# Multi-phase transformer stack with gated-linear, sparse and windowed attention and feed-forward layers

A Trainium2 kernel in Tile, and a series of changes to it. Each change is traced through the code, then its result is given.

The kernel runs a chain of phases over 512 tokens of width 1024, with the residual held in four blocks of 128 tokens and the matmul input held transposed as a high part `xh` and a low part `xl`. `WeightStream` loads weight chunks and splits them the same way, and `mm3` forms each product from three matmuls in PSUM, whose banks carry the tags `a` (four), `b` (two) and `t` (two). `nat_last` closes a phase: for each token block it adds the last product and then calls a list of numbered stages, which normalise the block and prepare the next phase. The attention phases run small units through `pipeline`, which calls each unit's stages at fixed slot offsets and fills the gaps with dense matmul work. Order between engines comes from the dependencies recorded for each tile, and each tag shares a fixed number of buffers.

## The inputs

The reference program's inputs, by name, type and shape:

~~~text
x: float32 [1, 512, 1024]
norm_g: float32 [2, 4, 1024]
ffn_w1: float32 [2, 1024, 4096]
ffn_w2: float32 [2, 4096, 1024]
e_w_in: float32 [1, 1024, 2856]
e_w_out: float32 [1, 1024, 1024]
gla_w_gate: float32 [1, 16, 256]
gla_b_gate: float32 [1, 256]
gla_norm: float32 [1, 4, 128]
nsa_gate_b: float32 [1, 24]
nsa_cmp_pos: float32 [1, 2, 32, 64]
nsa_cmp_w1: float32 [1, 2, 2048, 128]
nsa_cmp_w2: float32 [1, 2, 128, 64]
o_w_in: float32 [1, 1024, 4096]
o_ln_g: float32 [1, 2048]
o_ln_b: float32 [1, 2048]
o_w_s: float32 [1, 8, 128, 128]
o_b_s: float32 [1, 8, 128]
o_w_out: float32 [1, 2048, 1024]
ln0_g_2: float32 [1024]
ln0_b_2: float32 [1024]
w_in_2: float32 [1, 1024, 4352]
b_in_2: float32 [1, 4352]
na_rpb_2: float32 [1, 8, 15, 31]
swa_sink_2: float32 [1, 8]
w_branch_na_2: float32 [1, 512, 1024]
w_branch_swa_2: float32 [1, 512, 1024]
w_out_2: float32 [1, 1024, 1024]
b_out_2: float32 [1, 1024]
ln1_g_2: float32 [1, 1024]
ln1_b_2: float32 [1, 1024]
w_ff1_2: float32 [1, 1024, 4096]
b_ff1_2: float32 [1, 4096]
w_ff2_2: float32 [1, 4096, 1024]
b_ff2_2: float32 [1, 1024]
ln2_g_2: float32 [1, 1024]
ln2_b_2: float32 [1, 1024]
~~~

## The kernel

This version passes the check below. Parts that the changes do not touch are left out, as marked.

~~~python
from contextlib import ExitStack
import numpy as np
import concourse.bass as bass
import concourse.tile as tile
from concourse import mybir
F32 = mybir.dt.float32
F32R = mybir.dt.float32r
BF16 = mybir.dt.bfloat16
I32 = mybir.dt.int32
AF = mybir.ActivationFunctionType
ALU = mybir.AluOpType
AX = mybir.AxisListType.X
PSUM = bass.MemoryType.PSUM
DRAM = bass.MemoryType.DRAM
T = 512
D = 1024
FF = 4096
EPS = 1e-6
LN_EPS = 1e-5
ALPHA = 2.0 ** 0.25
NEG = -1e30
P_BIN, P_BFF1, P_OLG, P_OLB, P_BGATE, P_NG, P_LN, P_END = 0, 34, 66, 82, 98, 100, 132, 164
C_ID, C_CM, C_CADD, C_CMUL, C_RST, C_GLM, C_NAW, C_SWM, C_PERM, C_COS, C_SIN, C_TRIL, C_END = (
# ... lines 24 to 61 left out
class WeightStream:
# ... lines 63 to 69 left out
    def load_upto(self, n):
        while self.loaded < min(n, len(self.specs)):
            i = self.loaded
            _, k, w, pieces, _, _ = self.specs[i]
            r = self.pool.tile([128, k, w], F32, name="wraw", bufs=self.raw_bufs)
# ... lines 75 to 78 left out
    def start_split(self):
# ... lines 80 to 87 left out
        elif len(self.live) < self.bufs:
            wh = self.pool.tile([128, k, w], F32R, name="wh", bufs=self.bufs)
            wl = self.pool.tile([128, k, w], F32R, name="wl", bufs=self.bufs)
# ... lines 91 to 102 left out
    def tick_low(self):
        for f in self.rest:
            f()
        self.rest = []
    def tick_high(self):
        if not self.pending and not self.start_split():
            return
        nc = self.nc
        i, a, n, perm, gain = self.pending.pop(0)
        wh, wl = self.split[i]
        r = self.raw[i]
        if gain is None:
            parts = [slice(a, a + n)]
        else:
            parts = [slice(k, k + 1) for k in range(a, a + n)]
        for p in parts:
            views = [(r[:, p, :], wh[:, p, :], wl[:, p, :])]
            if perm:
                w = r.shape[2] // 2
                views = [[r[:, p, w * g:w * g + w].rearrange("p k (i c) -> p k i c", c=64)]
                         + [t[:, p, :].rearrange("p k (i g c) -> p g k i c", g=2, c=64)[:, g] for t in (wh, wl)]
                         for g in range(2)]
            for src, h, lo in views:
                g = None if gain is None else self.par[:, gain + p.start:gain + p.start + 1]
                if g is None:
                    nc.scalar.activation(h, src, AF.Copy)
                else:
                    nc.scalar.activation(h, src, AF.Copy, scale=g)
                self.rest.append(lambda h=h, lo=lo, src=src, g=g: self.low(h, lo, src, g))
        if not self.pending:
            self.rest.append(lambda: (self.raw.pop(i), self.load_upto(i + 1 + self.raw_bufs)))
# ... lines 134 to 138 left out
    def beat(self):
        if self.paused:
            return
        self.tick()
        if self.started - (1 if self.pending else 0) - self.pos < 3:
            self.tick()
# ... lines 145 to 147 left out
    def take(self, key, pair=False):
# ... lines 149 to 151 left out
        self.live = [c for c in self.live if c >= i - pair]
        while self.started <= i or (self.pending and self.pending[0][0] <= i):
            n = len(self.pending)
            self.tick()
            assert self.pending or n, key
        self.pos += 1
        return self.split.pop(i)
A_ = slice(None)
def t_spec(key, w, c0, n=256, gain=None):
    return (key, 8, n, [(A_, A_, A_, w.rearrange("(k p) c -> p k c", p=128)[:, :, c0:c0 + n])], False, gain)
def n_spec(key, w, r0, c0, perm=False, gain=None):
    return (key, 4, 512, [(A_, A_, A_, w.rearrange("(k p) c -> p k c", p=128)[:, r0 // 128:r0 // 128 + 4, c0:c0 + 512])],
            perm, None if gain is None else gain + r0 // 128)
class Kernel:
    def __init__(self, tc, ins, out, cst, first=0, last=5):
# ... lines 167 to 170 left out
        self.guard, self.row_scale = {}, {}
    def build(self):
        tc, nc = self.tc, self.nc
        with self.ctx as ctx:
            self.fix = ctx.enter_context(tc.tile_pool(name="fix", bufs=1))
            self.wpool = ctx.enter_context(tc.tile_pool(name="wts", bufs=1))
            self.small = ctx.enter_context(tc.tile_pool(name="small", bufs=6))
            self.ps = ctx.enter_context(tc.tile_pool(name="ps", bufs=1, space=PSUM))
            self.dram = ctx.enter_context(tc.tile_pool(name="scratch", bufs=1, space=DRAM))
            ctx.enter_context(tc.manual_schedule())
            self.body()
    def bank(self, tag, shape, dt=F32):
        return self.ps.tile(shape, dt, name="ps_" + tag, bufs={"a": 4, "b": 2, "t": 2}[tag])
# ... lines 184 to 200 left out
    def body(self):
        nc, i = self.nc, self.i
        self.ident = self.fix.tile([128, 128], F32, name="ident")
        self.par = self.fix.tile([128, P_END], F32, name="par")
        self.power = self.fix.tile([128, 1], F32, name="power")
        self.junk = self.fix.tile([128, 1024], BF16, name="junk")
        self.h = self.fix.tile([128, 4, D], F32, name="h")
        self.xh = self.fix.tile([128, 8, T], F32R, name="xh")
        self.xl = self.fix.tile([128, 8, T], F32R, name="xl")
        self.W = WeightStream(nc, self.wpool, self.weight_specs(), self.par)
        tmp = self.fix.tile([128, 4, D], F32, name="acc")
# ... lines 212 to 254 left out
    def params(self):
# ... lines 256 to 261 left out
        self.nc.vector.tensor_copy(ln[:, 1::2], p[:, 1::2])
        self.nc.vector.tensor_scalar(ln[:, 0::2], p[:, 0::2], 1 / ALPHA, None, op0=ALU.mult)
    def bcast(self, pool, name, src, bufs=1, queue=None):
        n = src.shape[0]
        t = pool.tile([128, n], F32, name=name, bufs=bufs)
        (queue or self.nc.gpsimd).dma_start(t, bass.AP(tensor=src.tensor, offset=src.offset, ap=[[0, 128], [1, n]]))
        return t
    def mm3(self, ps, sh, sl, mh, ml, start, stop):
        mm = self.nc.tensor.matmul
        mm(ps, sh, mh, start=start, stop=False)
        mm(ps, sh, ml, start=False, stop=False)
        mm(ps, sl, mh, start=False, stop=stop)
    def split(self, h, lo, src, scale=None, bias=None):
        nc = self.nc
        if scale is None:
            nc.scalar.activation(h, src, AF.Copy)
            if self.defer is not None:
                self.defer.append(lambda: nc.vector.tensor_tensor(lo, src, h.bitcast(F32), op=ALU.subtract))
                return
            nc.vector.tensor_tensor(lo, src, h.bitcast(F32), op=ALU.subtract)
        else:
            nc.scalar.activation(h, src, AF.Copy, scale=scale)
            nc.vector.scalar_tensor_tensor(lo, in0=src, scalar=scale, in1=h.bitcast(F32),
                                           op0=ALU.mult, op1=ALU.subtract)
    def t_step(self, ps, ch, cols, tsl=slice(0, T), k0=0, ks=None):
        wh, wl = ch
        for k in ks or range(wh.shape[1]):
            self.mm3(ps[:, tsl], wh[:, k, cols], wl[:, k, cols], self.xh[:, k0 + k, tsl], self.xl[:, k0 + k, tsl],
                     k0 + k == 0, k0 + k == 7)
            if k % 4 == 3:
                self.W.beat()
    def n_step(self, ps, chs, tb):
        tok = slice(128 * tb, 128 * tb + 128)
        for k in range(8):
            wh, wl = chs[k // 4]
            self.mm3(ps, self.xh[:, k, tok], self.xl[:, k, tok], wh[:, k % 4, :], wl[:, k % 4, :], k == 0, k == 7)
            if k % 4 == 3:
                self.W.beat()
    def t_phase(self, keys, evac, halves=False):
        if halves:
            chs, banks = [], [self.bank("a", [128, T]) for _ in range(4)]
            self.run_tail(1)
            for th in range(2):
                for m in range(4):
                    if th == 0:
                        if m % 2 == 0:
                            chs.append(self.W.take(keys[m // 2], pair=m == 2))
                        else:
                            self.run_tail(1)
                    self.t_step(banks[m], chs[m // 2], slice(128 * (m % 2), 128 * (m % 2) + 128),
                                slice(256 * th, 256 * th + 256))
                    if th == 1:
                        evac(m, banks[m])
                        yield m
            return
        m = 0
        for key in keys:
            ch = self.W.take(key)
            for c in range(ch[0].shape[2] // 128):
                b = self.bank("b", [128, T])
                self.t_step(b, ch, slice(128 * c, 128 * c + 128))
                evac(m, b)
                m += 1
                yield m
    def tiles(self, keys, evac):
        m = 0
        for key in keys:
            ch = self.W.take(key)
            for c in range(ch[0].shape[2] // 128):
                b = self.bank("a", [128, T])
                for half in range(2):
                    self.t_step(b, ch, slice(128 * c, 128 * c + 128), ks=range(4 * half, 4 * half + 4))
                    if half:
                        evac(m, b)
                    yield
                m += 1
    def rstd(self, ss, scale, eps, mul=1.0, keep=None):
        nc, s = self.nc, self.small
        n = ss.shape[1]
        v = s.tile([128, n], F32, name="rs_v")
        r = s.tile([128, n], F32, name=keep or "rs_r", bufs=4 if keep else None)
        e = eps / mul ** 2 if isinstance(eps, float) else eps
        nc.gpsimd.tensor_scalar(v, ss, scale / mul ** 2, e, op0=ALU.mult, op1=ALU.add)
        nc.gpsimd.tensor_tensor(r, v, self.power.to_broadcast([128, n]), op=ALU.pow)
        return r
    def sumsq(self, src):
        ss = self.small.tile([128, 1], F32, name="ss")
        self.nc.scalar.activation(self.junk[:, :src.shape[-1]], src, AF.Square, accum_out=ss)
        return ss
    def ln_stats(self, src, n):
        nc, s = self.nc, self.small
        st = s.tile([128, 4, 6], F32, name="bn_s")
        mv = s.tile([128, 2], F32, name="bn_mv")
# ... lines 355 to 370 left out
    def pre_stages(self, kind, tb):
        nc, h, st = self.nc, self.h[:, tb, :], {}
        def nothing():
            pass
        if kind == "rms":
            def b1():
                st["ss"] = self.sumsq(h)
            def b2():
                r = self.rstd(st["ss"], 1.0 / D, EPS)
                st["d"] = self.small.tile([128, 128], F32, name="diag", bufs=3)
                nc.scalar.activation(st["d"], self.ident, AF.Copy, scale=r)
            return [b1, b2, lambda: self.transpose8(h, tb, st["d"])]
        if kind in ("mlp", "sgu"):
            def b1():
                st["ss"] = self.sumsq(h)
            def b2():
                if kind == "sgu":
                    self.row_scale[tb] = self.rstd(st["ss"], 1.0 / D, EPS, keep="scale")
                    return
                v = self.small.tile([128, 1], F32, name="rs_v")
                g = self.guard[tb] = self.small.tile([128, 1], F32, name="guard", bufs=4)
                nc.gpsimd.tensor_scalar(v, st["ss"], EPS ** 0.5 / D, EPS ** 1.5, op0=ALU.mult, op1=ALU.add)
                nc.gpsimd.tensor_tensor(g, v, v, op=ALU.mult)
            return [b1, b2, lambda: self.transpose8(h, tb)]
        if kind == "ln0":
            def b1():
                st["mv"] = self.ln_stats(h, D)
            def b2():
                self.ln_hat(h, h, st["mv"], ALPHA)
            return [b1, b2, lambda: self.transpose_ln(h, tb, P_LN, self.acc[:, tb, :])]
        return [nothing, nothing, lambda: self.transpose_ln(self.acc[:, tb, :], tb, P_LN + 16, self.h[:, tb, :])]
    def ln_hat(self, dst, src, mv, mul=1.0):
        nc = self.nc
        r = self.rstd(mv[:, 1:2], 1.0, LN_EPS, mul)
        m = self.small.tile([128, 1], F32, name="nmr")
        nc.gpsimd.tensor_scalar(m, mv[:, 0:1], -1.0, None, op0=ALU.mult)
        nc.gpsimd.tensor_tensor(m, m, r, op=ALU.mult)
        nc.scalar.activation(dst, src, AF.Identity, scale=r, bias=m)
    def transpose_ln(self, src, tb, col, buf):
        nc = self.nc
        tok = slice(128 * tb, 128 * tb + 128)
        for g in range(2):
            p = self.bank("t", [128, 4, 128])
            t = buf[:, 512 * g:512 * g + 512].rearrange("p (c t) -> p c t", c=4)
            for c in range(4):
                k = 4 * g + c
                nc.tensor.transpose(p[:, c, :], src[:, 128 * k:128 * k + 128], self.ident)
            for c in range(4):
                k = col + 4 * g + c
                nc.scalar.activation(t[:, c, :], p[:, c, :], AF.Identity, scale=self.par[:, k:k + 1],
                                     bias=self.par[:, k + 8:k + 9])
            self.split(self.xh[:, 4 * g:4 * g + 4, tok], self.xl[:, 4 * g:4 * g + 4, tok], t)
    def start(self, kind):
        st = [self.pre_stages(kind, tb) for tb in range(4)]
        early = self.first > 0
        if early:
            self.params()
            self.acc = self.fix.tile([128, 4, D], F32, name="acc")
# ... lines 429 to 472 left out
    def nat_last(self, kh, kl, keys, acc, post, nxt):
        nc = self.nc
        c0, c1 = self.W.take(keys[0]), self.W.take(keys[1], pair=True)
        st = {}
        def run(tb, n):
            if 0 <= tb < 4 and n < len(st[tb]):
                st[tb][n]()
        for s in range(4):
            if s == 3 and not nxt:
                run(2, 2)
# ... lines 483 to 486 left out
            for ks in (range(0, cut), range(cut, 4)):
                for c, ch in enumerate((c0, c1)):
                    for k in ks:
                        self.mm3(bs[c], kh[:, k, tok], kl[:, k, tok], ch[0][:, k, :], ch[1][:, k, :], k == 0, k == 3)
                if ks.stop == (4 if early else cut):
                    self.defer = []
                    run(s - 1 if early else s - 2, 5)
                    later, self.defer = self.defer, None
                if ks.start + s == 0:
# ... lines 496 to 498 left out
            st[s] = stages + (self.pre_stages(nxt, s) if nxt else [])
            run(s - 1, 4)
            for c in range(2):
                a = acc[:, s, 512 * c:512 * c + 512]
                nc.vector.tensor_tensor(a, a, bs[c], op=ALU.add)
                half(c)
            run(s, 0)
            for f in later or []:
                f()
            self.W.tick_low()
            run(s, 1)
            run(s if nxt or s == 3 else s - 1, 2)
            if s < 3:
                self.W.tick_high()
                self.W.tick_high()
            run(s, 3)
        if nxt in ("mlp", "sgu"):
            self.tail = [lambda: None, lambda: None, lambda: (run(3, 5), run(3, 4))]
            return
        self.tail = [lambda: run(3, 4), lambda: run(2, 5), lambda: run(3, 5)]
    def run_tail(self, n=3):
        for _ in range(n):
            if self.tail:
                self.tail.pop(0)()
        if not self.tail:
            hooks, self.hooks = self.hooks, []
            for f in hooks:
# ... lines 526 to 541 left out
            def a2():
                st["r"] = self.rstd(st["ss"], 1.0 / D, self.guard[tb] if guarded else EPS)
            def b0():
                nc.vector.scalar_tensor_tensor(h, in0=ag, scalar=st["r"], in1=h, op0=ALU.mult, op1=ALU.add)
# ... lines 546 to 550 left out
    def ffn(self, name, nxt, bias, prepare, acc_init):
        nc = self.nc
        got = []
        with self.tc.tile_pool(name="ffn", bufs=2) as pool:
# ... lines 555 to 557 left out
            for p in range(8):
                hh = pool.tile([128, 4, T], F32R, name="hid_h", bufs=1)
                hl = pool.tile([128, 4, T], F32R, name="hid_l", bufs=1)
                def evac(m, ps):
                    r = pool.tile([128, T], F32, name="relu")
# ... lines 563 to 575 left out
                else:
                    self.gained = pool.tile([128, 2, D], F32, name="gained", bufs=1)
# ... lines 578 to 580 left out
    def home(self, pool, name):
        def f():
            t = pool.tile([128, 2, 4, 512], F32R, name=name, bufs=1)
            return t[:, 0], t[:, 1]
# ... lines 585 to 589 left out
    def ffn_rms(self, ph, nxt):
        def prepare(pool):
            self.acc = acc = self.fix.tile([128, 4, D], F32, name="acc")
# ... lines 593 to 597 left out
    def phase5(self, nxt):
        def prepare(pool):
            i = self.i
            self.affine_rows(pool.tile([128, 2, D], F32, name="rows", bufs=1), i["ln1_g_2"][0], i["ln1_b_2"][0],
# ... lines 602 to 606 left out
    def affine_rows(self, t, g, b, bias):
# ... lines 608 to 610 left out
        c = self.bcast(self.fix, "g_post", bias)
        nc.gpsimd.tensor_scalar(t[:, 1, :], t[:, 1, :], ALPHA, None, op0=ALU.mult)
        nc.gpsimd.tensor_tensor(t[:, 1, :], t[:, 1, :], c, op=ALU.add)
        self.rows = t[:, 0, :], t[:, 1, :]
    def affine(self, t, after=None):
        for tb in range(4):
            a = t[:, tb, :]
            self.nc.gpsimd.tensor_tensor(a, a, self.rows[0], op=ALU.mult)
            self.nc.gpsimd.tensor_tensor(a, a, self.rows[1], op=ALU.add)
            if after:
                after(tb, a)
    def ln_post(self, acc, out=None):
        def make(tb):
            nc, st = self.nc, {}
            a = acc[:, tb, :]
            bn = self.small.tile([128, 4, 6], F32, name="bn_s")
            def half(c):
                nc.vector.bn_stats(bn[:, c, :], a[:, 512 * c:512 * c + 512])
            def a1():
                st["mv"] = self.small.tile([128, 2], F32, name="bn_mv")
                nc.vector.bn_aggr(st["mv"], bn[:, :2, :])
            def a2():
                if out is None:
                    self.ln_hat(a, a, st["mv"], ALPHA)
                elif tb < 3:
                    self.ln_hat(a, a, st["mv"])
                    nc.gpsimd.tensor_tensor(a, a, out[0], op=ALU.mult)
                else:
                    st["r"] = self.rstd(st["mv"][:, 1:2], 1.0, LN_EPS)
            def b0():
                if out is None:
                    return
                g, b = out
                if tb < 3:
                    nc.vector.tensor_tensor(a, a, b, op=ALU.add)
                    nc.sync.dma_start(self.out[0][128 * tb:128 * tb + 128, :], a)
                    return
                for c in range(2):
                    x = a[:, 512 * c:512 * c + 512]
                    cs = slice(512 * c, 512 * c + 512)
                    nc.vector.scalar_tensor_tensor(x, in0=x, scalar=st["mv"][:, 0:1], in1=g[:, cs], op0=ALU.subtract,
                                                   op1=ALU.mult)
                    nc.vector.scalar_tensor_tensor(x, in0=x, scalar=st["r"], in1=b[:, cs], op0=ALU.mult, op1=ALU.add)
                    nc.sync.dma_start(self.out[0][128 * tb:128 * tb + 128, cs], x)
            return half, [a1, a2, b0]
        return make
    def specs0(self, s):
# ... lines 658 to 670 left out
        for k in range(2):
            s.append(n_spec(f"e.nq{k}", w, 512 * k, 1552, perm=True, gain=g))
        s.append(t_spec("e.vs", w, 2448, 128, gain=g))
        s.append(t_spec("e.c", w, 2064, gain=g))
# ... lines 675 to 681 left out
    def phase0(self, nxt):
        nc, i = self.nc, self.i
        got = {}
        def prepare():
            self.lin = self.fix.tile([128, 2, 4, 512], F32, name="acc")
            nc.gpsimd.memset(self.lin[:, 1, 0, 0:256], 0.0)
            self.go = self.fix.tile([128, 2, 4, T], F32R, name="h")
            got["g"] = self.bcast(self.fix, "g_post", i["norm_g"][0, 1])
        self.after_tail(prepare)
        self.gates = self.fix.tile([128, 4, 24], F32, name="gates")
        with self.tc.tile_pool(name="mid", bufs=1) as mid:
            self.att = mid.tile([128, 8, T], F32, name="att")
            with self.tc.tile_pool(name="gla", bufs=1) as pool:
                self.gla(pool, mid)
            with self.tc.tile_pool(name="nsa", bufs=1) as pool:
# ... lines 697 to 699 left out
                self.gained = mid.tile([128, 2, D], F32, name="att")
# ... lines 701 to 706 left out
    def gla(self, pool, mid):
        nc, i = self.nc, self.i
        cst = self.cst
        e3, m1 = [mid.tile([128, 2, T], F32, name=f"m{n}") for n in range(2)]
        rst, sg = m1[:, 0, :], m1[:, 1, :]
        glm = pool.tile([128, 128], F32, name="glm")
        nc.sync.dma_start(rst, cst[:, C_RST:C_RST + 512])
        nc.sync.dma_start(glm, cst[:, C_GLM:C_GLM + 128])
        wg = pool.tile([16, 256], F32, name="wg")
# ... lines 716 to 718 left out
        cm = mid.tile([128, 512], F32, name="cm")
        cmask = mid.tile([128, 2, 4, 32], F32, name="cmask")
        pos = mid.tile([32, 128], F32, name="pos")
        w2 = mid.tile([128, 3, 64], F32, name="cw2")
# ... lines 723 to 728 left out
        glr = pool.tile([128, T], F32, name="glr")
        gv = pool.tile([128, 4, 512], F32, name="gv")
        e1 = pool.tile([128, 2, T], F32, name="e1")
        e2 = pool.tile([128, 2, T], F32, name="e2")
        dec = pool.tile([128, 2, 8], F32, name="dec")
        kend = pool.tile([128, 4, 256], F32, name="kend")
        am = [pool.tile([128, 4, 128], F32, name=f"am{n}") for n in range(2)]
        nc.gpsimd.memset(am[0], 0.0)
        nc.gpsimd.memset(am[1], 0.0)
        def gate_logs():
# ... lines 739 to 748 left out
            for m in range(2):
                nc.vector.tensor_tensor(e2[:, m], e2[:, m], e1[:, m], op=ALU.subtract)
                nc.vector.tensor_tensor_scan(e3[:, m], rst, e2[:, m], 0.0, op0=ALU.mult, op1=ALU.add)
            for m in range(2):
                b = e3[:, m].rearrange("p (c t) -> p c t", t=64)
# ... lines 754 to 756 left out
                last = pool.tile([128, 8, 1], F32, name="last", bufs=2)
# ... lines 758 to 760 left out
        def ng_gates():
            p = self.bank("t", [128, 4, 128])
            for tb in range(4):
                nc.tensor.transpose(p[:, tb, :], glr[:, 128 * tb:128 * tb + 128], self.ident)
            g = self.gates
            nc.vector.tensor_tensor(g, p[:, :, 96:120], gb[:, None, :].to_broadcast([128, 4, 24]), op=ALU.add)
            nc.scalar.activation(g, g, AF.Exp, scale=-1.0)
            nc.vector.tensor_scalar(g, g, 1.0, None, op0=ALU.add)
            nc.vector.reciprocal(g, g)
        def v_nat(slot, ps):
            t = pool.tile([128, T], F32, name="vt", bufs=2)
            nc.scalar.activation(t, ps, AF.Copy)
            p = self.bank("t", [128, 4, 128])
            for tb in range(4):
                nc.tensor.transpose(p[:, tb, :], t[:, 128 * tb:128 * tb + 128], self.ident)
            nc.vector.tensor_copy(self.att[:, slot, :], p.rearrange("p a b -> p (a b)"))
        def evac_ab(m, ps):
            if m == 0:
                nc.scalar.activation(glr, ps, AF.Copy)
            elif m < 3:
                nc.scalar.activation(self.att[:, 3 + m, :], ps, AF.Copy)
            else:
                v_nat(7, ps)
        chs = [self.W.take("e.v0"), self.W.take("e.v1", pair=True)]
        for tb in range(4):
            b = self.bank("b", [128, 512])
# ... lines 787 to 827 left out
        def outs(tb):
            ss = self.small.tile([128, 4], F32, name="ss4")
# ... lines 830 to 844 left out
            og = pool.tile([128, 4, 128], F32, name="og", bufs=2)
# ... lines 846 to 875 left out
        def step(n):
            for _ in range(n):
                if work:
                    work.pop(0)()
        banks = [self.bank("a", [128, T]) for _ in range(2)] + [self.bank("b", [128, T]) for _ in range(2)]
        for kk in range(2):
            ch = self.W.take(f"e.nq{kk}")
            for m in range(4):
                self.t_step(banks[m], ch, slice(128 * m, 128 * m + 128), k0=4 * kk)
                if kk == 1:
                    nc.scalar.activation(self.att[:, m, :], banks[m], AF.Copy, scale=0.125)
                step(1)
        for _ in self.t_phase(["e.vs"], lambda m, ps: v_nat(6, ps)):
            step(1)
        self.kc2 = []
        def evac_c(n, ps):
            lo, hi = slice(0, 64), slice(64, 128)
            k = mid.tile([128, 2, T], F32, name=f"m{n}")
# ... lines 894 to 900 left out
        step(len(work))
    def pipeline(self, units, skews, filler=None):
        n = len(units)
        for slot in range(n + max(skews)):
            for s, k in enumerate(skews):
                u = slot - k
                if 0 <= u < n and units[u][s] is not None:
                    units[u][s]()
            if filler:
                filler(slot)
    def nsa(self, pool):
        nc, i, att, kc2 = self.nc, self.i, self.att, self.kc2
        self.no = pool.tile([128, 2, 4, T], F32R, name="no")
        w1 = pool.tile([128, 2, 16, 128], F32, name="cw1")
        self.W.place["e.on0"] = self.home(pool, "cw1")
        cm, cmask, pos, w2 = self.nsa_small
        for n in range(2):
            nc.sync.dma_start(w1[:, n], i["nsa_cmp_w1"][0, n].rearrange("(l p) h -> p l h", p=128))
        post = pool.tile([128, 32], F32, name="post")
        kcm = pool.tile([128, 32], F32, name="kcm")
        vbd = pool.tile([128, 2, 4, 64], F32, name="vbd")
        nc.gpsimd.memset(vbd, 0.0)
        g4 = pool.tile([128, 2, 4, 32], F32, name="cs", bufs=2)
        probs = self.fix.tile([128, 4, 2, T], F32, name="xh")
        xl = self.fix.tile([128, 4, 2, T], F32, name="xl")
        blocks = xl[:, 0:2].rearrange("p n a t -> p n (a t)")
        probs_t = xl[:, 2:4].rearrange("p n a (b t) -> p n a b t", t=128)
        self.acc = self.fix.tile([128, 4, D], F32, name="acc")
# ... lines 929 to 939 left out
        def compress(n):
# ... lines 941 to 943 left out
            hid = pool.tile([62, 128], F32, name="hid")
            nc.scalar.activation(hid, p, AF.Gelu_apprx_tanh)
            cg.append(hid)
        def hidden(n):
            p = self.bank("a", [128, 2, 31])
            nc.tensor.transpose(p, cg[n], self.ident[0:62, 0:62])
            cg[n] = pool.tile([128, 2, 32], F32, name="cg", bufs=2)
# ... lines 951 to 966 left out
        def cmp_unit(n):
            tok = slice(128 * n, 128 * n + 128)
            d = {}
            def s1():
# ... lines 971 to 974 left out
                s = pool.tile([128, 8, 32], F32, name="cs", bufs=2)
                m = self.small.tile([128, 8], F32, name="cmx")
                rs = self.small.tile([128, 8], F32, name="crs")
# ... lines 978 to 991 left out
            def s2():
# ... lines 993 to 995 left out
                pct[n] = pool.tile([128, 2, 128], F32, name="pct", bufs=2)
# ... lines 997 to 1005 left out
        def unit(n, q, br):
            tok, nk = slice(128 * n, 128 * n + 128), 128 * n + 128
            d = {}
            def s1():
                P = probs[:, turn[0] % 4]
                turn[0] += 1
                sm = self.small.tile([128, 2], F32, name="sm")
                for hp in range(2):
# ... lines 1014 to 1016 left out
                    mx = self.small.tile([128, 1], F32, name="mx")
# ... lines 1018 to 1026 left out
            def s2():
                PT = probs_t[:, turn[1] % 2]
# ... lines 1029 to 1079 left out
        fills = (0, 0, 1, 1, 2, 2, 4, 5, 6, 7, 10, 13, 16, 19, 22, 25)
        def filler(slot):
            if slot in fill:
                fill[slot]()
# ... lines 1084 to 1088 left out
        self.h = self.fix.tile([128, 4, D], F32, name="h")
        self.xh = self.fix.tile([128, 8, T], F32R, name="xh")
        self.xl = self.fix.tile([128, 8, T], F32R, name="xl")
# ... lines 1092 to 1114 left out
    def phase4(self, nxt):
        with self.tc.tile_pool(name="gates", bufs=2) as sgp:
            self.attention(nxt, sgp)
    def attention(self, nxt, sgp):
        nc, i, cst = self.nc, self.i, self.cst
        hs = self.dram.tile([T, D], F32, name="h_scr")
        got = {}
        sg = {}
        def gate(m, ps, mp=0):
            t = sgp.tile([128, T], F32, name=f"sg{m // 2}")
# ... lines 1125 to 1127 left out
        with self.tc.tile_pool(name="att2", bufs=1) as pool:
            par8 = pool.tile([128, 34], F32, name="par8")
            nc.vector.tensor_scalar(par8, self.par[:, P_BIN:P_BIN + 34], 0.125, None, op0=ALU.mult)
            cos = pool.tile([128, T], F32, name="G", bufs=4)
            sin = pool.tile([128, T], F32, name="G", bufs=4)
            perm = pool.tile([128, 128], F32, name="Bc", bufs=4)
            swm = pool.tile([128, 384], F32, name="swm")
            nawm = pool.tile([128, 4, 32], F32, name="nawm")
            sink = pool.tile([128, 8], F32, name="sink")
            nsink = pool.tile([128, 8], F32, name="nsink")
            qb = pool.tile([128, 4, T], F32, name="qb")
            kb = pool.tile([128, T], F32, name="kb")
            vb = pool.tile([128, 4, 128], F32, name="vb")
            def prepare():
                vt = pool.tile([128, 7, 512], F32, name="vt")
                self.affine_rows(vt[:, 0:4, :].rearrange("p (n a) b -> p n (a b)", n=2), i["ln0_g_2"], i["ln0_b_2"],
                                 i["b_out_2"][0])
                for t, c in ((cos, C_COS), (sin, C_SIN), (perm, C_PERM), (swm, C_SWM)):
                    nc.gpsimd.dma_start(t, cst[:, c:c + t.shape[1]])
                nc.gpsimd.dma_start(nawm.rearrange("p a b -> p (a b)"), cst[:, C_NAW:C_NAW + 128])
# ... lines 1148 to 1151 left out
                got["vt"] = pool.tile([128, 7, 512], F32, name="vt")
                got["qk"] = self.fix.tile([128, 8, T], F32, name="acc")
                got["no"] = self.fix.tile([128, 2, 4, T], F32R, name="h")
            self.after_tail(prepare)
            def perm_view(ap):
                return ap.rearrange("p (c r w) -> p c r w", c=8, r=8)
            def nat_view(ap):
                return ap.rearrange("p (r c w) -> p c r w", c=8, r=8)
            def evac_n(m, ps):
                bias = self.par[:, P_BIN + m:P_BIN + m + 1]
                if m < 4:
                    nc.scalar.activation(perm_view(got["qk"][:, m, :]), nat_view(ps), AF.Identity, scale=0.125,
                                         bias=par8[:, m:m + 1])
                elif m < 8:
                    nc.scalar.activation(perm_view(got["qk"][:, m, :]), nat_view(ps), AF.Identity, bias=bias)
                else:
                    t = pool.tile([128, T], F32, name="P", bufs=4)
                    nc.scalar.activation(perm_view(t), nat_view(ps), AF.Identity, bias=bias)
                    for c0, n in ((0, 4), (4, 3)):
                        p = self.bank("t", [128, 4, 128])
                        for c in range(n):
                            nc.tensor.transpose(p[:, c, :], t[:, 64 * (c0 + c):64 * (c0 + c) + 128], self.ident)
                        nc.vector.tensor_copy(got["vt"][:, c0:c0 + n, 128 * (m - 8):128 * (m - 8) + 128], p[:, 0:n, :])
            for _ in self.t_phase(["a.n0", "a.n1"], evac_n, halves=True):
                pass
            for _ in self.t_phase([f"a.n{c}" for c in range(2, 6)], lambda m, ps: evac_n(m + 4, ps)):
                pass
            def rope(dst, ps, scale, bias):
                x = pool.tile([128, T], F32, name="P", bufs=4)
                nc.scalar.activation(x, ps, AF.Identity, scale=scale, bias=bias)
                p = self.bank("t", [128, T])
                nc.tensor.matmul(p, perm, x, start=True, stop=True)
                nc.vector.tensor_tensor(dst, p, sin, op=ALU.mult)
                nc.gpsimd.tensor_tensor(x, x, cos, op=ALU.mult)
                nc.vector.tensor_tensor(dst, dst, x, op=ALU.add)
            def evac_kv(m, ps):
                if m == 0:
                    rope(kb, ps, 1.0, self.par[:, P_BIN + 16:P_BIN + 17])
                else:
                    t = pool.tile([128, T], F32, name="P", bufs=4)
                    nc.scalar.activation(t, ps, AF.Identity, bias=self.par[:, P_BIN + 17:P_BIN + 18])
                    p = self.bank("t", [128, 4, 128])
                    for tb in range(4):
                        nc.tensor.transpose(p[:, tb, :], t[:, 128 * tb:128 * tb + 128], self.ident)
                    nc.vector.tensor_copy(vb, p)
            def evac_swa(m, ps):
                if m < 4:
                    rope(qb[:, m, :], ps, 0.125, par8[:, 12 + m:13 + m])
                else:
                    evac_kv(m - 4, ps)
            oacc, G = {}, {}
            def softmax(P, hp, s, add, nk, init, sm):
                mx = self.small.tile([128, 1], F32, name="mx")
                nc.vector.tensor_tensor_reduce(out=P[:, hp, :nk], in0=s, in1=add, scale=-1.0, scalar=init, op0=ALU.add,
                                               op1=ALU.min, accum_out=mx)
                nc.scalar.activation(P[:, hp, :nk], P[:, hp, :nk], AF.Exp, scale=-1.0, bias=mx, accum_out=sm[:, hp:hp + 1])
# ... lines 1208 to 1212 left out
            def na_bias(q):
                for hp in range(2):
                    g = pool.tile([128, 8, 64], F32, name="G", bufs=4)
                    for c in range(2):
                        a = self.rpb[:, :]
                        src = bass.AP(tensor=a.tensor, offset=a.offset + (2 * q + hp) * 1024 + 8 * c,
                                      ap=[[64, 8], [1, 8], [1, 512]])
                        nc.sync.dma_start(g[64 * c:64 * c + 64].rearrange("p a b -> p (a b)"), src)
                    G[q, hp] = g
            def na_unit(q, b):
                c0 = (0, 1, 3, 4)[b]
                cc0 = 8 * c0 - 16 * b + 16
                d = {}
                def s0():
                    if b == 0:
                        na_bias(q)
                    d["B"] = []
                    for hp in range(2):
                        t = pool.tile([128, 256], F32, name="Bc", bufs=4)
                        a = G[q, hp][:, 0, 0:1]
                        src = bass.AP(tensor=a.tensor, offset=a.offset + 448 + 47 - cc0,
                                      ap=[list(a.ap[0]), [-8, 4], [-64, 8], [-1, 8]])
                        m = nawm[:, b, :].rearrange("p (c w) -> p c w", c=4)[:, :, None, :].to_broadcast([128, 4, 8, 8])
                        nc.gpsimd.tensor_tensor(t.rearrange("p (c r w) -> p c r w", c=4, r=8), src, m, op=ALU.add)
                        d["B"].append(t)
                def s1():
                    P = pool.tile([128, 2, 384], F32, name="P", bufs=4)
                    sm = self.small.tile([128, 2], F32, name="sm")
                    qk = got["qk"]
                    for hp in range(2):
                        r = slice(64 * hp, 64 * hp + 64)
                        s = self.bank("a", [128, 256])
                        nc.tensor.matmul(s, qk[r, q, 128 * b:128 * b + 128], qk[r, 4 + q, 64 * c0:64 * c0 + 256],
                                         start=True, stop=True)
                        softmax(P, hp, s, d["B"][hp], 256, 3e38, sm)
                    d["P"] = normalize(P, 256, sm)
                def s2():
                    PT = pool.tile([128, 2, 3, 128], F32, name="PT", bufs=2)
                    p = self.bank("t", [128, 2, 2, 128])
                    for hp in range(2):
                        for k in range(2):
                            nc.tensor.transpose(p[:, hp, k, :], d["P"][:, hp, 128 * k:128 * k + 128], self.ident)
                    if b % 2:
                        nc.scalar.activation(PT[:, :, 0:2, :], p, AF.Copy)
                    else:
                        nc.vector.tensor_copy(PT[:, :, 0:2, :], p)
                    d["PT"] = PT
                def s3():
                    if b == 0:
                        oacc[q] = self.bank("b", [128, T])
                    o = oacc[q]
                    for k in range(2):
                        for hp in range(2):
                            hd = 2 * q + hp
                            nc.tensor.matmul(o[64 * hp:64 * hp + 64, 128 * b:128 * b + 128],
                                             got["vt"][:, c0 + 2 * k, 64 * hd:64 * hd + 64], d["PT"][:, hp, k, :],
                                             start=k == 0, stop=k == 1)
                    if b == 3:
                        no = got["no"]
                        self.split(nat_view(no[:, 0, q, :]), nat_view(no[:, 1, q, :]), perm_view(o))
                return [s0, s1, s2, s3]
            dense = self.tiles(["a.q0", "a.q1", "a.kv"], evac_swa)
            self.pipeline([na_unit(q, b) for q in range(4) for b in range(4)], (0, 1, 3, 4), lambda slot: next(dense, None))
            for _ in dense:
                pass
            so = self.fix.tile([128, 2, 4, T], F32R, name="acc")
            def swa_unit(q, n):
                k0 = max(0, n - 1)
                nb = min(3, n + 1) - k0 + 1
                nk, m0 = 128 * nb, 128 * (k0 - n + 1)
                d = {}
                def s1():
                    P = pool.tile([128, 2, 384], F32, name="P", bufs=4)
                    sm = self.small.tile([128, 2], F32, name="sm")
                    es = self.small.tile([128, 2], F32, name="es")
                    for hp in range(2):
                        r, hd = slice(64 * hp, 64 * hp + 64), q + 4 * hp
                        s = self.bank("a", [128, 384])
                        nc.tensor.matmul(s[:, :nk], qb[r, q, 128 * n:128 * n + 128], kb[r, 128 * k0:128 * k0 + nk],
                                         start=True, stop=True)
                        mx = softmax(P, hp, s[:, :nk], swm[:, m0:m0 + nk], nk, nsink[:, hd:hd + 1], sm)
                        nc.scalar.activation(es[:, hp:hp + 1], sink[:, hd:hd + 1], AF.Exp, bias=mx)
                    nc.vector.tensor_tensor(sm, sm, es, op=ALU.add)
                    d["P"] = normalize(P, nk, sm)
                def s2():
                    PT = pool.tile([128, 2, 3, 128], F32, name="PT", bufs=2)
                    for hp in range(2):
                        p = self.bank("t", [128, 3, 128])
                        for k in range(nb):
                            nc.tensor.transpose(p[:, k, :], d["P"][:, hp, 128 * k:128 * k + 128], self.ident)
                        if hp:
                            nc.scalar.activation(PT[:, hp, :nb, :], p[:, :nb, :], AF.Copy)
                        else:
                            nc.vector.tensor_copy(PT[:, hp, :nb, :], p[:, :nb, :])
                    d["PT"] = PT
                def s3():
                    if n == 0:
                        oacc[q] = self.bank("b", [128, T])
                    o = oacc[q]
                    for k in range(nb):
                        for hp in range(2):
                            nc.tensor.matmul(o[64 * hp:64 * hp + 64, 128 * n:128 * n + 128],
                                             vb[:, k0 + k, 64 * hp:64 * hp + 64], d["PT"][:, hp, k, :],
                                             start=k == 0, stop=k == nb - 1)
                    if n == 3:
                        self.split(so[:, 0, q, :], so[:, 1, q, :], o)
                return [s1, s2, s3]
# ... lines 1320 to 1323 left out
        with self.tc.tile_pool(name="mix", bufs=1) as pool:
            self.W.place["a.o10"] = self.home(pool, "last")
            mh = pool.tile([128, 8, T], F32R, name="mh")
            ml = pool.tile([128, 8, T], F32R, name="ml")
# ... lines 1328 to 1344 left out
            self.acc = acc = self.fix.tile([128, 4, D], F32, name="acc")
            for tb in range(4):
                nc.gpsimd.dma_start(acc[:, tb, :], hs[128 * tb:128 * tb + 128, :])
            self.h = self.fix.tile([128, 4, D], F32, name="h")
# ... lines 1349 to 1351 left out
    def rpb_table(self, buf):
# ... lines 1353 to 1360 left out
        self.rpb = self.dram.tile([8, 1024], F32, name="rpb")
# ... lines 1362 to 1372 left out
    def phase2(self, nxt):
        nc, i = self.nc, self.i
        got = {}
        with self.tc.tile_pool(name="sgu", bufs=1) as pool:
            v = [pool.tile([128, 4, 512], F32, name=f"v{c}") for c in range(4)]
            self.W.place["s.o30"] = lambda: [pool.tile([128, 4, 512], F32R, name=f"v{c}") for c in range(2)]
            wst = pool.tile([128, 8, 128], F32, name="wst")
            bsb = self.bcast(pool, "bsb", i["o_b_s"][0].rearrange("g t -> (g t)"))
            ones = pool.tile([128, 128], F32, name="ones")
            nc.vector.memset(ones, 1.0)
            def prepare():
                raw = self.fix.tile([128, 4, D], F32, name="acc")
# ... lines 1385 to 1391 left out
            st = self.small.tile([128, 4, 4, 6], F32, name="sgu_st", bufs=1)
            scale = pool.tile([128, 4, 128], F32, name="scale")
# ... lines 1394 to 1408 left out
            def norm_v():
                mv = self.small.tile([128, 4, 2], F32, name="sgu_mv", bufs=1)
# ... lines 1411 to 1420 left out
            for tb in range(4):
                diag = self.small.tile([128, 128], F32, name="diag", bufs=3)
# ... lines 1423 to 1425 left out
            acc = self.fix.tile([128, 4, D], F32, name="acc")
            for p in range(4):
                yh = pool.tile([128, 4, T], F32R, name="yh")
                yl = pool.tile([128, 4, T], F32R, name="yl")
                def evac(m, ps):
                    ct = 4 * p + m
                    g = ct // 2
                    u = pool.tile([128, T], F32, name="u", bufs=2)
# ... lines 1434 to 1441 left out
                    cc = pool.tile([128, 128], F32, name="cc", bufs=2)
                    nc.vector.scalar_tensor_tensor(cc, in0=rs, scalar=self.par[:, P_OLB + ct:P_OLB + ct + 1],
                                                   in1=bsb[:, 128 * g:128 * g + 128], op0=ALU.mult, op1=ALU.add)
                    y = pool.tile([128, 4, 128], F32, name="y")
# ... lines 1446 to 1458 left out
                else:
                    self.gained = pool.tile([128, 2, D], F32, name="v2")
# ... lines 1461 to 1465 left out
_INS = ["x", "norm_g", "ffn_w1", "ffn_w2", "e_w_in", "e_w_out", "gla_w_gate", "gla_b_gate", "gla_norm",
# ... lines 1467 to 1470 left out
_OUTS = [((1, 512, 1024), "float32")]
def kernel(**inputs):
# ... lines 1473 to 1480 left out
    for name, a in given.items():
        a = np.ascontiguousarray(a)
        arrays[f"in_{name}_dram"] = a
        aps[name] = nc.dram_tensor(f"in_{name}_dram", a.shape, _mybir.dt.from_np(a.dtype), kind="ExternalInput").ap()
    outs = []
    for n, (shape, dtype) in enumerate(_OUTS):
        dt = _mybir.dt.from_np(np.dtype(dtype))
        outs.append(nc.dram_tensor(f"out_{n}_dram", shape, dt, kind="ExternalOutput").ap())
# ... lines 1489 to 1495 left out
~~~

## The check

Each version is built for the chip and then run in the instruction-level simulator with its race detector on. The run must end, and the outputs must be finite and agree with the reference within bounds. A version can fail by a data race (a PSUM bank conflict among them), a semaphore race, a deadlock, NaN or inf, wrong values, a read of memory that it has not written, or a refusal by the build. The simulator fills memory that was never written with NaN and refuses most reads of bytes that still belong to an earlier tile. Tile gives a tile its slot at its first write; tiles of one tag take their slots in the order in which the code first writes them, while other ready work may be reordered; a deadlock over slots is found when the kernel is built.

## Change 1, to the kernel above

~~~diff
--- before.py
+++ after.py
@@ -507,7 +507,7 @@
                 f()
             self.W.tick_low()
             run(s, 1)
-            run(s if nxt or s == 3 else s - 1, 2)
+            run(s, 2)
             if s < 3:
                 self.W.tick_high()
                 self.W.tick_high()
~~~

The change makes `nat_last` call `run(s, 2)` in every iteration, where without `nxt` blocks 0 to 2 previously ran stage 2 later. Two things are to be checked: whether `a2` of each token block, with its write of `a`, comes before that block's `b0`, and whether `b0` is run exactly once for each token block when `nxt` is empty.

In the final layer norm the stage list is `[a1, a2, b0]`. Iteration `s` calls `run(s, 0)`, `run(s, 1)` and then `run(s, 2)`. For blocks 0 to 2, `a2` writes `a` through `ln_hat` and the GpSimd multiply by `out[0]`; `b0` then has VectorE add `b` to the same `a`. The recorded dependency on `a` orders the two, so each of these blocks is normalised before its `b0`. For block 3, `a2` only sets `st["r"]`, and `b0` itself normalises.

The new line runs `b0` for block 0 at `s` = 0, block 1 at 1, block 2 at 2 and block 3 at 3. The head of the loop still holds `if s == 3 and not nxt:` with `run(2, 2)`, and `st[2]` still has its three stages. Block 2 therefore gets `b0` a second time.

That `b0` is not repeatable. The first call leaves x̂·g + b in `a` and stores it. The second executes `nc.vector.tensor_tensor(a, a, b, op=ALU.add)` again and stores x̂·g + 2b over output rows 256 to 383. Those 128 rows carry the bias twice, while the other blocks are stored once.

Verdict: it gives wrong values.

Result: the version gave wrong values.

~~~text
output 0 (1, 512, 1024): relative error 2.808e-02 (under 2e-2 is asked for); farthest at (0, 373, 507): 1.7993453741073608 for 1.590011477470398
~~~

## Change 2, to the kernel above

This one passes the check and is taken as given; a later change starts from it.

~~~diff
--- before.py
+++ after.py
@@ -168,7 +168,7 @@
         self.first, self.last = first, last
         self.ctx = ExitStack()
         self.tail, self.hooks, self.defer = [], [], None
-        self.guard, self.row_scale = {}, {}
+        self.guard, self.row_scale, self.late = {}, {}, []
     def build(self):
         tc, nc = self.tc, self.nc
         with self.ctx as ctx:
@@ -283,11 +283,17 @@
             nc.scalar.activation(h, src, AF.Copy, scale=scale)
             nc.vector.scalar_tensor_tensor(lo, in0=src, scalar=scale, in1=h.bitcast(F32),
                                            op0=ALU.mult, op1=ALU.subtract)
+    def flush(self):
+        late, self.late = self.late, []
+        for f in late:
+            f()
     def t_step(self, ps, ch, cols, tsl=slice(0, T), k0=0, ks=None):
         wh, wl = ch
         for k in ks or range(wh.shape[1]):
             self.mm3(ps[:, tsl], wh[:, k, cols], wl[:, k, cols], self.xh[:, k0 + k, tsl], self.xl[:, k0 + k, tsl],
                      k0 + k == 0, k0 + k == 7)
+            if k % 4 == 2:
+                self.flush()
             if k % 4 == 3:
                 self.W.beat()
     def n_step(self, ps, chs, tb):
@@ -295,6 +301,8 @@
         for k in range(8):
             wh, wl = chs[k // 4]
             self.mm3(ps, self.xh[:, k, tok], self.xl[:, k, tok], wh[:, k % 4, :], wl[:, k % 4, :], k == 0, k == 7)
+            if k % 4 == 2:
+                self.flush()
             if k % 4 == 3:
                 self.W.beat()
     def t_phase(self, keys, evac, halves=False):
@@ -478,8 +486,6 @@
             if 0 <= tb < 4 and n < len(st[tb]):
                 st[tb][n]()
         for s in range(4):
-            if s == 3 and not nxt:
-                run(2, 2)
             tok = slice(128 * s, 128 * s + 128)
             bs = [self.bank("a", [128, 512]) for _ in range(2)]
             early = nxt in ("mlp", "sgu")
@@ -507,7 +513,10 @@
                 f()
             self.W.tick_low()
             run(s, 1)
-            run(s if nxt or s == 3 else s - 1, 2)
+            if not nxt:
+                run(s - 1, 2)
+            if nxt or s == 3:
+                run(s, 2)
             if s < 3:
                 self.W.tick_high()
                 self.W.tick_high()
@@ -770,10 +779,12 @@
         def v_nat(slot, ps):
             t = pool.tile([128, T], F32, name="vt", bufs=2)
             nc.scalar.activation(t, ps, AF.Copy)
-            p = self.bank("t", [128, 4, 128])
-            for tb in range(4):
-                nc.tensor.transpose(p[:, tb, :], t[:, 128 * tb:128 * tb + 128], self.ident)
-            nc.vector.tensor_copy(self.att[:, slot, :], p.rearrange("p a b -> p (a b)"))
+            def turn():
+                p = self.bank("t", [128, 4, 128])
+                for tb in range(4):
+                    nc.tensor.transpose(p[:, tb, :], t[:, 128 * tb:128 * tb + 128], self.ident)
+                nc.vector.tensor_copy(self.att[:, slot, :], p.rearrange("p a b -> p (a b)"))
+            self.late.append(turn)
         def evac_ab(m, ps):
             if m == 0:
                 nc.scalar.activation(glr, ps, AF.Copy)
@@ -898,6 +909,7 @@
             nc.vector.tensor_copy(k[lo, 1, :], ps[hi])
         for _ in self.t_phase(["e.c"], evac_c):
             step(1)
+        self.flush()
         step(len(work))
     def pipeline(self, units, skews, filler=None):
         n = len(units)
@@ -1167,11 +1179,13 @@
                 else:
                     t = pool.tile([128, T], F32, name="P", bufs=4)
                     nc.scalar.activation(perm_view(t), nat_view(ps), AF.Identity, bias=bias)
-                    for c0, n in ((0, 4), (4, 3)):
-                        p = self.bank("t", [128, 4, 128])
-                        for c in range(n):
-                            nc.tensor.transpose(p[:, c, :], t[:, 64 * (c0 + c):64 * (c0 + c) + 128], self.ident)
-                        nc.vector.tensor_copy(got["vt"][:, c0:c0 + n, 128 * (m - 8):128 * (m - 8) + 128], p[:, 0:n, :])
+                    def turn():
+                        for c0, n in ((0, 4), (4, 3)):
+                            p = self.bank("t", [128, 4, 128])
+                            for c in range(n):
+                                nc.tensor.transpose(p[:, c, :], t[:, 64 * (c0 + c):64 * (c0 + c) + 128], self.ident)
+                            nc.vector.tensor_copy(got["vt"][:, c0:c0 + n, 128 * (m - 8):128 * (m - 8) + 128], p[:, 0:n, :])
+                    self.late.append(turn)
             for _ in self.t_phase(["a.n0", "a.n1"], evac_n, halves=True):
                 pass
             for _ in self.t_phase([f"a.n{c}" for c in range(2, 6)], lambda m, ps: evac_n(m + 4, ps)):
@@ -1272,9 +1286,11 @@
                         self.split(nat_view(no[:, 0, q, :]), nat_view(no[:, 1, q, :]), perm_view(o))
                 return [s0, s1, s2, s3]
             dense = self.tiles(["a.q0", "a.q1", "a.kv"], evac_swa)
+            next(dense)
             self.pipeline([na_unit(q, b) for q in range(4) for b in range(4)], (0, 1, 3, 4), lambda slot: next(dense, None))
             for _ in dense:
                 pass
+            self.flush()
             so = self.fix.tile([128, 2, 4, T], F32R, name="acc")
             def swa_unit(q, n):
                 k0 = max(0, n - 1)
~~~

## Change 3, to the kernel above

~~~diff
--- before.py
+++ after.py
@@ -396,12 +396,12 @@
             def b1():
                 st["mv"] = self.ln_stats(h, D)
             def b2():
-                self.ln_hat(h, h, st["mv"], ALPHA)
+                self.ln_hat(h, h, st["mv"])
             return [b1, b2, lambda: self.transpose_ln(h, tb, P_LN, self.acc[:, tb, :])]
         return [nothing, nothing, lambda: self.transpose_ln(self.acc[:, tb, :], tb, P_LN + 16, self.h[:, tb, :])]
-    def ln_hat(self, dst, src, mv, mul=1.0):
+    def ln_hat(self, dst, src, mv):
         nc = self.nc
-        r = self.rstd(mv[:, 1:2], 1.0, LN_EPS, mul)
+        r = self.rstd(mv[:, 1:2], 1.0, LN_EPS, ALPHA)
         m = self.small.tile([128, 1], F32, name="nmr")
         nc.gpsimd.tensor_scalar(m, mv[:, 0:1], -1.0, None, op0=ALU.mult)
         nc.gpsimd.tensor_tensor(m, m, r, op=ALU.mult)
@@ -478,8 +478,6 @@
             if 0 <= tb < 4 and n < len(st[tb]):
                 st[tb][n]()
         for s in range(4):
-            if s == 3 and not nxt:
-                run(2, 2)
             tok = slice(128 * s, 128 * s + 128)
             bs = [self.bank("a", [128, 512]) for _ in range(2)]
             early = nxt in ("mlp", "sgu")
@@ -507,7 +505,7 @@
                 f()
             self.W.tick_low()
             run(s, 1)
-            run(s if nxt or s == 3 else s - 1, 2)
+            run(s, 2)
             if s < 3:
                 self.W.tick_high()
                 self.W.tick_high()
@@ -631,20 +629,13 @@
                 nc.vector.bn_aggr(st["mv"], bn[:, :2, :])
             def a2():
                 if out is None:
-                    self.ln_hat(a, a, st["mv"], ALPHA)
-                elif tb < 3:
                     self.ln_hat(a, a, st["mv"])
-                    nc.gpsimd.tensor_tensor(a, a, out[0], op=ALU.mult)
                 else:
                     st["r"] = self.rstd(st["mv"][:, 1:2], 1.0, LN_EPS)
             def b0():
                 if out is None:
                     return
                 g, b = out
-                if tb < 3:
-                    nc.vector.tensor_tensor(a, a, b, op=ALU.add)
-                    nc.sync.dma_start(self.out[0][128 * tb:128 * tb + 128, :], a)
-                    return
                 for c in range(2):
                     x = a[:, 512 * c:512 * c + 512]
                     cs = slice(512 * c, 512 * c + 512)
~~~

The change fixes `ln_hat`'s multiplier at `ALPHA`, gives all token blocks of the final layer norm the two-half path in `b0`, and runs stage 2 in its own iteration. Two things are to be checked: whether every remaining caller of `ln_hat` needs the factor `ALPHA`, and whether `b0` runs once per block, on an unnormalized `a` with `st["r"]` already set.

Three printed calls reach `ln_hat`. `b2` of `ln0` and `a2` with `out is None` both passed `ALPHA`; the third, with the default 1.0, stood in the `tb < 3` branch, which is deleted. `rstd` with `mul` divides scale and epsilon by `ALPHA` squared, so `r` carries the factor `ALPHA`, and `m` is the negated mean times `r`. Both remaining callers get what they had. The final norm calls `rstd` itself with `mul` 1.0.

With `nxt` empty the list has three stages. Iteration `s` calls `run(s, 0)`, `run(s, 1)` and `run(s, 2)`, and the extra `run(2, 2)` at the head is gone, so there are four `b0` calls, one per block. Stage numbers 3 to 5 exceed the list and do nothing.

In the final norm `a2` now writes only `st["r"]`, so `a` is still the raw sum. In `b0` each half takes (a − mean)·g and then multiplies by `st["r"]` and adds `b`, which is the layer norm. The VectorE read of `st["r"]` depends on the GpSimd write. Eight stores cover disjoint output pieces.

Verdict: it passes the check.

Result: the version passed the check.

## Change 4, on top of change 2

~~~diff
--- before.py
+++ after.py
@@ -779,12 +779,10 @@
         def v_nat(slot, ps):
             t = pool.tile([128, T], F32, name="vt", bufs=2)
             nc.scalar.activation(t, ps, AF.Copy)
-            def turn():
-                p = self.bank("t", [128, 4, 128])
-                for tb in range(4):
-                    nc.tensor.transpose(p[:, tb, :], t[:, 128 * tb:128 * tb + 128], self.ident)
-                nc.vector.tensor_copy(self.att[:, slot, :], p.rearrange("p a b -> p (a b)"))
-            self.late.append(turn)
+            p = self.bank("t", [128, 4, 128])
+            for tb in range(4):
+                nc.tensor.transpose(p[:, tb, :], t[:, 128 * tb:128 * tb + 128], self.ident)
+            nc.vector.tensor_copy(self.att[:, slot, :], p.rearrange("p a b -> p (a b)"))
         def evac_ab(m, ps):
             if m == 0:
                 nc.scalar.activation(glr, ps, AF.Copy)
@@ -909,7 +907,6 @@
             nc.vector.tensor_copy(k[lo, 1, :], ps[hi])
         for _ in self.t_phase(["e.c"], evac_c):
             step(1)
-        self.flush()
         step(len(work))
     def pipeline(self, units, skews, filler=None):
         n = len(units)
@@ -1193,21 +1190,25 @@
             def rope(dst, ps, scale, bias):
                 x = pool.tile([128, T], F32, name="P", bufs=4)
                 nc.scalar.activation(x, ps, AF.Identity, scale=scale, bias=bias)
-                p = self.bank("t", [128, T])
-                nc.tensor.matmul(p, perm, x, start=True, stop=True)
-                nc.vector.tensor_tensor(dst, p, sin, op=ALU.mult)
-                nc.gpsimd.tensor_tensor(x, x, cos, op=ALU.mult)
-                nc.vector.tensor_tensor(dst, dst, x, op=ALU.add)
+                def turn():
+                    p = self.bank("t", [128, T])
+                    nc.tensor.matmul(p, perm, x, start=True, stop=True)
+                    nc.vector.tensor_tensor(dst, p, sin, op=ALU.mult)
+                    nc.gpsimd.tensor_tensor(x, x, cos, op=ALU.mult)
+                    nc.vector.tensor_tensor(dst, dst, x, op=ALU.add)
+                self.late.append(turn)
             def evac_kv(m, ps):
                 if m == 0:
                     rope(kb, ps, 1.0, self.par[:, P_BIN + 16:P_BIN + 17])
                 else:
                     t = pool.tile([128, T], F32, name="P", bufs=4)
                     nc.scalar.activation(t, ps, AF.Identity, bias=self.par[:, P_BIN + 17:P_BIN + 18])
-                    p = self.bank("t", [128, 4, 128])
-                    for tb in range(4):
-                        nc.tensor.transpose(p[:, tb, :], t[:, 128 * tb:128 * tb + 128], self.ident)
-                    nc.vector.tensor_copy(vb, p)
+                    def turn():
+                        p = self.bank("t", [128, 4, 128])
+                        for tb in range(4):
+                            nc.tensor.transpose(p[:, tb, :], t[:, 128 * tb:128 * tb + 128], self.ident)
+                        nc.vector.tensor_copy(vb, p)
+                    self.late.append(turn)
             def evac_swa(m, ps):
                 if m < 4:
                     rope(qb[:, m, :], ps, 0.125, par8[:, 12 + m:13 + m])
~~~

The change emits `v_nat`'s transposes at once again and instead queues the second part of `rope` and the transposes in `evac_kv` on `self.late`. Two things are to be checked: whether the four `P` buffers suffice for the queued `x` and `t` tiles beside the `P` tiles of `na_unit`, and whether `qb`, `kb` and `vb` are all written before `swa_unit` reads them.

A unit's `P` is first written in `s1`, at offset 1, and last read in `s2`, at offset 3. In slot t, `s1` writes unit t−1's tile while those of t−2 and t−3 are held: three. `tiles` yields after each half tile. An `x` or `t` is written at a second half, and its `turn` leaves at `k` = 2 of the following first half, so at most one is queued. Three plus one equals `bufs=4`. The sixth tile's `t` waits for `self.flush()` through the remaining slots, still as the single extra tile. The last `evac_n` tile is released in `next(dense)`, before any unit writes `P`.

`evac_swa` fills `qb` for `m` = 0 to 3, `kb` for 4 and `vb` for 5. Six tiles make twelve half steps: one in `next(dense)`, eleven within the twenty slots. The first five turns leave in the next tile's first half, and the sixth leaves in `self.flush()` after `for _ in dense:`. `swa_unit` is defined below that line, so its matmuls come after all three writes. `v_nat` queues nothing now, so `gla` needs no `flush`.

Verdict: it passes the check.

Result: the version passed the check.
